# A change to a kernel

A Trainium2 kernel in Tile for eight cores. Each change is traced through the code before it is run; then its result is given, and at the end why.

## The inputs

From the reference program:

~~~python
D_MODEL = 2048
BATCH = 1
SEQ = 512
DEPTH = 1
D_MIX = D_MODEL
ROPE_THETA = 10000.0
RMS_EPS = 1e-6
NEG_INF = -1e30
TINY = 1e-30
Q_BLOCK = 128
WIDTH_A = D_MIX // 2
HEAD_DIM_A = 128
N_HEADS_A = WIDTH_A // HEAD_DIM_A
N_KV_A = 2
GROUP_A = N_HEADS_A // N_KV_A
KV_A = N_KV_A * HEAD_DIM_A
CMP_BLOCK = 32
CMP_STRIDE = 16
CMP_HIDDEN = 256
SEL_BLOCK = 64
SEL_TOPK = 16
SEL_Q_CHUNK = 32
WIN_A = 512
FORCE_SCORE = 1e4
WIDTH_B = D_MIX - WIDTH_A
HEAD_DIM_B = 64
N_HEADS_B = WIDTH_B // HEAD_DIM_B
N_KV_B = 2
GROUP_B = N_HEADS_B // N_KV_B
KV_B = N_KV_B * HEAD_DIM_B
WIN_B = 128
IN_SIZES = (WIDTH_A, KV_A, KV_A, KV_A, KV_A, KV_A, KV_A, WIDTH_A, 3 * N_HEADS_A,
            WIDTH_B, KV_B, KV_B, WIDTH_B)
D_IN = 2 * WIDTH_A + 6 * KV_A + 3 * N_HEADS_A + 2 * WIDTH_B + 2 * KV_B
kernel_name = 'nsa_swa_sink_hybrid_block'
_drawn_inputs = setup_float32
def setup_float32(seed: int = 0) -> dict:
    key = jax.random.key(0)
    ks = jax.random.split(key, 12)
    def nrm(k, shape, scale):
        return jax.random.normal(k, shape, jnp.float32) * scale
    flat_in = CMP_BLOCK * HEAD_DIM_A
    return {
        'x': nrm(ks[0], (BATCH, SEQ, D_MODEL), 1.0),
        'w_in': nrm(ks[1], (DEPTH, D_MODEL, D_IN), D_MODEL ** -0.5),
        'cmp_k_w1': nrm(ks[2], (DEPTH, flat_in, CMP_HIDDEN), flat_in ** -0.5),
        'cmp_k_w2': nrm(ks[3], (DEPTH, CMP_HIDDEN, HEAD_DIM_A), CMP_HIDDEN ** -0.5),
        'cmp_v_w1': nrm(ks[4], (DEPTH, flat_in, CMP_HIDDEN), flat_in ** -0.5),
        'cmp_v_w2': nrm(ks[5], (DEPTH, CMP_HIDDEN, HEAD_DIM_A), CMP_HIDDEN ** -0.5),
        'cmp_k_pos': nrm(ks[6], (DEPTH, CMP_BLOCK, HEAD_DIM_A), 0.1),
        'cmp_v_pos': nrm(ks[7], (DEPTH, CMP_BLOCK, HEAD_DIM_A), 0.1),
        'sinks': nrm(ks[8], (DEPTH, N_HEADS_B), 1.0),
        'w_out': nrm(ks[9], (DEPTH, D_MIX, D_MODEL), D_MIX ** -0.5),
        'norm_g': 1.0 + nrm(ks[10], (DEPTH, D_MODEL), 0.01),
        'final_g': 1.0 + nrm(ks[11], (D_MODEL,), 0.01),
    }
def setup_float32(seed=0):
    import zlib
    import numpy as np
    out = dict(_drawn_inputs(seed))
    spreads = {}
    factors = {'cmp_k_w1': 2.782,
     'cmp_k_w2': 2.803,
     'cmp_k_pos': 8.0,
     'cmp_v_pos': 12.824,
     'sinks': 36.586,
     'norm_g': 8.0,
     'final_g': 33.758}
    for name, (base, spread) in spreads.items():
        noise = np.random.default_rng([zlib.crc32(name.encode()), seed]).standard_normal(out[name].shape)
        drawn = base * np.exp(spread * noise) if base else spread * noise
        out[name] = __import__('jax').numpy.asarray(drawn.astype(out[name].dtype))
    for name, factor in factors.items():
        out[name] = (out[name] * factor).astype(out[name].dtype)
    return out
def setup_inputs():
    return {k: jnp.asarray(v).astype(jnp.bfloat16) for k, v in setup_float32(0).items()}
~~~

## The kernel

This version passes the check below.

~~~python
import contextlib
import numpy as np
import concourse.bass as bass
from concourse import mybir
from concourse.libnrt import PhysicalAddress, get_dma_mask_from_physical, logical_to_physical_core_id
bf = mybir.dt.bfloat16
fh = mybir.dt.float16
f32 = mybir.dt.float32
AF = mybir.ActivationFunctionType
OP = mybir.AluOpType
AX = mybir.AxisListType
RG = [list(range(8))]
NEG = -1e30
def input_shard_spec():
    a = ("core_a", "core_b", "hbm")
    return {
        "cmp_k_w1": (None, a, None),
        "cmp_v_w1": (None, a, None),
        "cmp_k_pos": (None, a, None),
        "cmp_v_pos": (None, a, None),
        "sinks": (None, ("core_a", "core_b")),
        "w_out": (None, None, a),
        "final_g": (a,),
    }
def _tables():
    import ml_dtypes
    tok = np.stack([np.r_[np.arange(0, 128), np.arange(384, 512)],
                    np.r_[np.arange(128, 256), np.arange(256, 384)]])
    inv128 = 10000.0 ** (-np.arange(0, 128, 2) / 128)
    inv64 = 10000.0 ** (-np.arange(0, 64, 2) / 64)
    a128 = np.concatenate([inv128, inv128])[:, None]
    a64 = np.concatenate([inv64] * 4)[:, None]
    tq = np.zeros((2, 128, 4, 256), np.float32)
    for th in range(2):
        t = tok[th][None, :]
        tq[th, :, 0] = np.cos(a128 * t)
        tq[th, :, 1] = np.sin(a128 * t) * np.where(np.arange(128) < 64, 1, -1)[:, None]
        tq[th, :, 2] = np.cos(a64 * t)
        tq[th, :, 3] = np.sin(a64 * t)
    ab = np.zeros((8, 128, 2), np.float32)
    ab[:, :, 0] = 1.0
    ab[2:4, :, 0] = 0.0
    ab[2:4, :, 1] = 1.0
    tkb = np.zeros((8, 128, 2, 2, 32), np.float32)
    tkb[:, :, 0] = 1.0
    for th in range(2):
        for s in range(2):
            t = tok[th][s * 128:(s + 1) * 128][:, None]
            tkb[6 + th, :, 0, s] = np.cos(t * inv64[None])
            tkb[6 + th, :, 1, s] = np.sin(t * inv64[None])
    cm = np.zeros((2, 128, 66), np.float32)
    for th in range(2):
        for s in range(2):
            c = np.arange(32)[None]
            ok = (c * 16 + 31 <= tok[th][s * 128:(s + 1) * 128][:, None]) & (c < 31)
            cm[th, :, s * 32:(s + 1) * 32] = np.where(ok, 0, NEG)
            cm[th, :, 64 + s] = ok.any(1)
    b16 = ml_dtypes.bfloat16
    return (tq.reshape(2, 128, 1024).astype(np.float16), ab, tkb.reshape(8, 128, 128).astype(np.float16), cm.astype(b16))
def kernel(tc, ins, outs):
    nc = tc.nc
    out = outs[0][0].rearrange("(n p) d -> n p d", p=128)
    x = ins["x"][0]
    w_in = ins["w_in"][0]
    tq_d, ab_d, tkb_d, cm_d = [nc.inline_tensor(a, name="ct%d" % n) for n, a in enumerate(_tables())]
    sp, pe, dve, act, pool = nc.sync, nc.tensor, nc.vector, nc.scalar, nc.gpsimd
    vpid = dve.partition_id()
    vg = vpid // 4
    vth = vpid % 2
    ppid = pe.partition_id()
    pth = ppid % 2
    qpid = pool.partition_id()
    qth = qpid % 2
    Dep, Cls, Rsn = mybir.DependencyInfo, mybir.DependencyClass, mybir.DependencyReason
    def nosync(a, b):
        return
    def after(a, b):
        tc.add_manual_dep(a.ins, b.ins.name, Dep(Cls.Sync, Rsn.DATA), reason="gate")
    ET = mybir.EngineType
    with tc.sbuf_pool(name="sb", bufs=1) as sb, tc.sbuf_pool(name="wk", bufs=2) as wk, \
            tc.psum_pool(name="ps", bufs=2) as ps, contextlib.ExitStack() as stack, \
            tc.manual_schedule(engines={ET.PE, ET.DVE, ET.Activation, ET.SP, ET.Pool}):
        def mm_bank(shape, dt=f32):
            return ps.tile(shape, dt, name="mm", tag="mm", bufs=2)
        def ss_bank(shape, dt=f32):
            return ps.tile(shape, dt, name="ss", tag="ss", bufs=2)
        def tt_bank():
            return ps.tile([128, 8, 128], fh, name="tt", tag="tt", bufs=2)
        def tt32_bank(shape):
            return ps.tile(shape, f32, name="tt32", tag="tt", bufs=2)
        cexp = sb.tile([128, 2], f32, name="cexp")
        dve.memset(cexp[:], -0.5)
        ep = sb.tile([128, 2, 8], f32, name="ep")
        dve.memset(ep[:], 1e-6 / 8)
        ep2 = sb.tile([128, 16], f32, name="ep2")
        dve.memset(ep2[:], 1e-6 / 16)
        junk = sb.tile([128, 8], f32, name="junk")
        idt = sb.tile([128, 128], fh, name="idt")
        pm = sb.tile([128, 128], fh, name="pm")
        idh, pm64 = idt[:], pm[:]
        act.activation(junk[:, 0:2], cexp[:], AF.Abs_reciprocal_sqrt)
        gr = sb.tile([16, 128], bf, name="gr")
        gr2 = sb.tile([8, 128], bf, name="gr2")
        pool.dma_start(out=gr[:], in_=ins["norm_g"][0].rearrange("(k p) -> k p", p=128))
        pool.memset(idh, 0.0)
        pool.affine_select(out=idh, in_=idh, compare_op=OP.not_equal, fill=1.0, base=0, pattern=[[-1, 128]], channel_multiplier=1)
        pool.dma_start(out=gr2[0:4], in_=ins["cmp_k_pos"][0])
        pool.dma_start(out=gr2[4:8], in_=ins["cmp_v_pos"][0])
        xt = sb.tile([128, 2, 2048], bf, name="xt", tag="xt", bufs=1)
        xrow = x.rearrange("(n p) d -> n p d", p=128)
        w4 = w_in.rearrange("(k p) n -> p k n", p=128)
        wkk = sb.tile([128, 16, 256], bf, name="wkk", tag="w", bufs=4)
        for arm in tc.SwitchCoreId([ET.SP], n=128):
            par = arm.logical % 2
            rk = arm.logical % 8
            ck = rk // 2 * 256 + rk // 6 * 256 + 1024
            for c in range(0, 2048, 512):
                sp.dma_start(out=xt[:, 0, c:c + 512], in_=xrow[par, :, c:c + 512])
            sp.dma_start(out=xt[:, 1, 0:1024], in_=xrow[3 - par, :, 0:1024])
            sp.dma_start(out=wkk[:, 0:4], in_=w4[:, 0:4, ck:ck + 256])
            sp.dma_start(out=wkk[:, 4:8], in_=w4[:, 4:8, ck:ck + 256])
            sp.dma_start(out=xt[:, 1, 1024:2048], in_=xrow[3 - par, :, 1024:2048])
            for k in range(8, 16, 4):
                sp.dma_start(out=wkk[:, k:k + 4], in_=w4[:, k:k + 4, ck:ck + 256])
        pid = sp.partition_id()
        ci = pid // 2
        th = pid % 2
        def load_w(name, col, parts=1, gate=None, tag="w", bufs=4):
            t = sb.tile([128, 16, 256], bf, name=name, tag=tag, bufs=bufs)
            n = 16 // parts
            for q in range(parts):
                load_part(t, col, q * n, (q + 1) * n, gate if q == 0 else None)
            return t
        def load_part(t, col, k0, k1, gate):
            d = sp.dma_start(out=t[:, k0:k1], in_=w4[:, k0:k1, bass.ds(col, 256)])
            if gate is not None:
                after(d, gate)
        i2 = pid // 4
        i3 = pid // 6
        cv = ci * 512 + i2 * 652 + i3 * 652 + 1792
        wv = sb.tile([128, 16, 256], bf, name="wv", tag="w", bufs=4)
        for q in range(2):
            load_part(wv, cv, 4 * q, 4 * q + 4, None)
        tq = sb.tile([128, 4, 256], fh, name="tq")
        tqv = tq_d.rearrange("v p f -> p v f")[:, bass.ds(th, 1), :].rearrange("p v (a b) -> p (v a) b", a=4)
        sp.dma_start(out=tq[:, 0:2], in_=tqv[:, 0:2])
        ab = sb.tile([128, 2], f32, name="ab")
        sp.dma_start(out=ab[:], in_=ab_d.rearrange("v p f -> p v f")[:, bass.ds(pid, 1), :].rearrange("p v f -> p (v f)"))
        for q in range(2, 4):
            load_part(wv, cv, 4 * q, 4 * q + 4, None)
        tkb = sb.tile([128, 2, 2, 32], fh, name="tkb")
        sp.dma_start(out=tkb[:], in_=tkb_d.rearrange("v p f -> p v f")[:, bass.ds(pid, 1), :].rearrange("p v (a b c) -> p (v a) b c", a=2, b=2))
        wqa = load_w("wqa", ci * 256, 2)
        w1 = sb.tile([128, 2, 4, 256], bf, name="w1")
        vr = sb.tile([128, 8, 2, 128], fh, name="vr")
        kr = sb.tile([128, 8, 256], fh, name="kr")
        hr = sb.tile([128, 8, 128], fh, name="hr")
        yr = [sb.tile([128, 8, 256], bf, name="yr%d" % s) for s in range(2)]
        yb = [sb.tile([128, 8, 256], bf, name="yb%d" % s) for s in range(2)]
        er = [sb.tile([128, 8, 130], f32, name="er%d" % t) for t in range(4)]
        cc = stack.enter_context(tc.collective(replica_groups=RG, shared_outs=[t[:] for t in (kr, vr, hr, *yr, *yb, *er)], sems=11))
        nsem = iter(cc.sems)
        def exchange(dst_ap, src_ap, dst, a2a=False):
            sem = next(nsem)
            if a2a:
                n = cc.remote_dma_broadcast_einops(dst_ap, src_ap, remote_sem=sem, rearrange="R p S f -> S p R f")
            else:
                n = cc.remote_dma_broadcast_einops(dst_ap, src_ap, remote_sem=sem, repeat="R p f -> S p R f")
            cc.wait_inc(sem, n, acquire=[dst[:]])
        wz_ = sb.tile([128, 512], fh, name="wz_")
        dve.memset(wz_[:], 0)
        KB = sb.tile([128, 2, 4, 128], fh, name="KB")
        VB = sb.tile([128, 2, 2, 2, 128], fh, name="VB")
        Pc = sb.tile([128, 4, 128], fh, name="Pc")
        hsv = sb.tile([128, 2, 128], fh, name="hsv")
        KC = sb.tile([128, 2, 2, 33, 4], fh, name="KC")
        mkA = sb.tile([128, 8, 256], fh, name="mkA")
        mkB = sb.tile([128, 8, 256], fh, name="mkB")
        mk = sb.tile([128, 6, 128], bf, name="mk")
        mk1 = sb.tile([128, 4, 128], bf, name="mk1")
        mk0 = sb.tile([128, 3, 256], bf, name="mk0")
        pool.memset(mkA[:, :, 128:256], 0)
        ones = sb.tile([128, 128], fh, name="ones")
        dve.memset(ones[:], 16.0)
        wrm = ps.tile([128, 512], f32, name="oA", tag="oA", bufs=1)
        def warm(n):
            for _ in range(n):
                pe.matmul(wrm[:], wz_[:, 0:128], wz_[:], start=True, stop=True)
        pe.matmul(wrm[:, 0:128], wz_[:, 0:128], wz_[:, bass.ds(pth * 128, 128)], start=True, stop=True)
        warm(1)
        ssq = sb.tile([128, 2, 8], f32, name="ssq")
        rst = sb.tile([128, 2], f32, name="rst")
        hT = sb.tile([128, 16, 2, 128], fh, name="hT")
        hR = sb.tile([128, 16, 2, 128], fh, name="hR")
        rB = sb.tile([128, 2, 128], fh, name="rB")
        gf = sb.tile([128, 16], f32, name="gf")
        pg = ss_bank([128, 16])
        jna = sb.tile([128, 768], bf, name="jna", tag="y0", bufs=1)
        def jn():
            return wk.tile([128, 512], bf, name="jn", bufs=3)
        def msq(s):
            ms = mss[s] = wk.tile([128, 1], f32, name="ms")
            dve.scalar_tensor_tensor(junk[:, 0:8], ssq[:, s], 1.0 / 2048, ep[:, 0], OP.mult, OP.add, accum_out=ms[:])
        def rsq(s):
            act.activation(rst[:, s:s + 1], mss[s][:], AF.Abs_reciprocal_sqrt)
        mss = {}
        def diag(s, eng):
            dg = wk.tile([128, 128], fh, name="dg")
            eng.tensor_scalar(dg[:], idh, rst[:, s:s + 1], None, OP.mult)
            dgs.append(dg)
        mkf = mk[:].rearrange("p a b -> p (a b)")
        def masks_a():
            pool.memset(mk[:, 1], NEG)
            pool.memset(mk[:, 2], 0)
            pool.memset(mk1[:], 0)
            for m in (0, 3, 5):
                pool.affine_select(out=mk[:, m], in_=mk[:, 2], compare_op=OP.is_ge, fill=NEG, base=0, pattern=[[-1, 128]], channel_multiplier=1)
            pool.affine_select(out=mk[:, 4], in_=mk[:, 2], compare_op=OP.is_ge, fill=NEG, base=-1, pattern=[[1, 128]], channel_multiplier=-1)
        def masks_b():
            pool.tensor_copy(mk1[:, 1], mkf[:, bass.ds(qth * 128, 128)])
            pool.tensor_copy(mk1[:, 3], mkf[:, bass.ds(qth * 128 + 256, 128)])
            pool.tensor_copy(mk0[:, 0], mkf[:, bass.ds(qth * 256, 256)])
            pool.tensor_copy(mk0[:, 1], mkf[:, bass.ds(qth * 512, 256)])
            pool.tensor_copy(mk0[:, 2], mkf[:, bass.ds(qth * 128 + 384, 256)])
        dgs = []
        dve.tensor_copy(junk[:, 2:4], wz_[:, bass.ds(vpid // 6, 2)])
        dve.tensor_copy(junk[:, 2:4], wz_[:, bass.ds(vg + vpid % 4, 2)])
        pool.tensor_copy(junk[:, 4:6], wz_[:, bass.ds(qth, 2)])
        pR = ps.tile([128, 3, 128], f32, name="pR", tag="oB", bufs=1)
        def spread(s, eng):
            pe.matmul(pR[:, s], ones[:], dgs[s][:], start=True, stop=True)
            eng(rB[:, s], pR[:, s])
        def norm(s, q, eng):
            eng.tensor_tensor(hT[:, 4 * q:4 * q + 4, s], hR[:, 4 * q:4 * q + 4, s], rB[:, s:s + 1].to_broadcast([128, 4, 128]), OP.mult)
        def sqd(s, a, b, j):
            dve.scalar_tensor_tensor(jn()[:, 0:b - a], xt[:, s, a:b], 1.0, xt[:, s, a:b], OP.mult, OP.mult, accum_out=ssq[:, s, j:j + 1])
        def sqa(s, a, b, j):
            act.activation(jn()[:, 0:b - a], xt[:, s, a:b], AF.Square, accum_out=ssq[:, s, j:j + 1])
        dve.memset(ssq[:], 0)
        sqp = wk.tile([128, 2, 512], bf, name="tz", bufs=2)
        sqp2 = wk.tile([128, 256], bf, name="tz", bufs=2)
        pT = {}
        def tgroup(s, q):
            p = pT[s, q] = ((ss_bank, mm_bank, tt32_bank, tt32_bank), (ss_bank, mm_bank, ss_bank, tt32_bank))[s][q]([128, 4, 128])
            for k in range(4):
                kk = q * 4 + k
                pe.matmul(p[:, k], xt[:, s, kk * 128:(kk + 1) * 128], idh, start=True, stop=True)
        def evac(s, q, on_dve, parts=1, mid=None):
            p = pT[s, q]
            if on_dve:
                n = 4 // parts
                for a in range(0, 4, n):
                    dve.tensor_tensor(hR[:, q * 4 + a:q * 4 + a + n, s], p[:, a:a + n], gf[:, q * 4 + a:q * 4 + a + n].unsqueeze(2).to_broadcast([128, n, 128]), OP.mult)
            else:
                for k in range(4):
                    kk = q * 4 + k
                    if k == 2 and mid:
                        mid()
                    act.activation(hR[:, kk, s], p[:, k], AF.Copy, scale=gf[:, kk:kk + 1])
        def kpart(k0, k1):
            for k in range(k0, k1):
                for c in range(2):
                    pe.matmul(pk[:, c], wkk[:, k, c * 128:(c + 1) * 128], hR[:, k].rearrange("p s t -> p (s t)"), start=False, stop=(k == 15 and c == 1))
        tgroup(0, 0)
        pe.matmul(pg[:], gr[:], idh[0:16, 0:16], start=True, stop=True)
        tgroup(0, 1)
        tgroup(0, 2)
        tgroup(0, 3)
        for q in range(4):
            sqd(0, q * 512, q * 512 + 256, 2 * q)
            sqa(0, q * 512 + 256, q * 512 + 512, 2 * q + 1)
            if q == 1:
                dve.tensor_scalar(gf[:], pg[:], 1.0 / 16, None, OP.mult)
        evac(0, 0, True, 2)
        msq(0)
        evac(0, 1, False, 1, lambda: rsq(0))
        for c in range(2):
            pool.tensor_tensor(sqp[:, c], xt[:, 1, c * 512:c * 512 + 512], xt[:, 1, c * 512:c * 512 + 512], OP.mult)
        pool.tensor_tensor(sqp2[:], xt[:, 1, 1024:1280], xt[:, 1, 1024:1280], OP.mult)
        tgroup(1, 0)
        tgroup(1, 1)
        evac(1, 0, True, 2)
        diag(0, dve)
        evac(0, 2, True)
        evac(1, 1, False)
        pk = ps.tile([128, 2, 256], f32, name="pk", tag="oA", bufs=1)
        def kslot(st, k0, k1):
            for k in range(k0, k1):
                for c in range(2):
                    pe.matmul(pk[:, c, st * 128:st * 128 + 128], wkk[:, k, c * 128:(c + 1) * 128], hR[:, k, st], start=(k == 0 and c == 0 and st == 0), stop=False)
        kslot(0, 0, 4)
        kslot(1, 0, 4)
        spread(0, act.copy)
        kslot(0, 4, 8)
        tgroup(1, 2)
        tgroup(1, 3)
        kslot(1, 4, 8)
        pe.matmul(pR[:, 2, 0:8], gr2[:], idh[0:8, 0:8], start=True, stop=True)
        evac(0, 3, False)
        for c in range(2):
            dve.tensor_scalar(jn()[:], sqp[:, c], 1.0, 0.0, OP.mult, OP.add, accum_out=ssq[:, 1, c:c + 1])
        evac(1, 2, True)
        evac(1, 3, True)
        for q in range(3):
            norm(0, q, pool)
        dve.tensor_scalar(jn()[:, 0:256], sqp2[:], 1.0, 0.0, OP.mult, OP.add, accum_out=ssq[:, 1, 2:3])
        act.activation(jna[:], xt[:, 1, 1280:2048], AF.Square, accum_out=ssq[:, 1, 3:4])
        kslot(0, 8, 12)
        kslot(1, 8, 12)
        msq(1)
        rsq(1)
        norm(0, 3, dve)
        diag(1, dve)
        kpart(12, 15)
        spread(1, act.copy)
        kpart(15, 16)
        def unit_chunk(p, w, c, k0, k1, last=None):
            m = None
            for k in range(k0, k1):
                m = pe.matmul(p[:, c], w[:, k, c * 128:(c + 1) * 128], hT[:, k].rearrange("p s t -> p (s t)"), start=(k == 0), stop=(k == 15))
                if k == 0 and last is not None:
                    nosync(m, last)
            return m
        def unit(w):
            p = mm_bank([128, 2, 256])
            unit_chunk(p, w, 1, 0, 16, unit_chunk(p, w, 0, 0, 16))
            return p
        def rope_raw(p, scale):
            raw = wk.tile([128, 512], fh, name="raw")
            act.activation(raw[:], p[:].rearrange("p c t -> p (c t)"), AF.Copy, scale=scale)
            return raw
        def rope_mul(raw, cos, sin):
            rv = raw[:].rearrange("p (c t) -> p c t", c=2)
            t1 = wk.tile([128, 2, 256], fh, name="t1")
            t2 = wk.tile([128, 2, 256], fh, name="t2")
            dve.tensor_tensor(t1[:], rv, cos.unsqueeze(1).to_broadcast([128, 2, 256]), OP.mult)
            dve.tensor_tensor(t2[:], rv, sin.unsqueeze(1).to_broadcast([128, 2, 256]), OP.mult)
            return t1, t2
        def rope_dve(p, cos, sin, dst):
            raw = wk.tile([128, 512], fh, name="raw")
            rv = raw[:].rearrange("p (c t) -> p c t", c=2)
            dve.tensor_tensor(rv, p[:], rB[:].rearrange("p s t -> p (s t)").unsqueeze(1).to_broadcast([128, 2, 256]), OP.mult)
            t1 = wk.tile([128, 2, 256], fh, name="t1")
            t2 = wk.tile([128, 2, 256], fh, name="t2")
            dve.tensor_tensor(t1[:], rv, cos.unsqueeze(1).to_broadcast([128, 2, 256]), OP.mult)
            for a, b in ((0, 64), (64, 0)):
                dve.tensor_tensor(t2[a:a + 64], rv[b:b + 64], sin[b:b + 64].unsqueeze(1).to_broadcast([64, 2, 256]), OP.mult)
            return dve.tensor_tensor(dst[:], t1[:], t2[:], OP.add)
        def rope_rot(t, pm, dst):
            pr = ss_bank([128, 512])
            pe.matmul(pr[:], idh, t[0][:].rearrange("p c t -> p (c t)"), start=True, stop=False)
            pe.matmul(pr[:], pm, t[1][:].rearrange("p c t -> p (c t)"), start=False, stop=True)
            return act.copy(dst[:].rearrange("p c t -> p (c t)"), pr[:])
        mineV = sb.tile([128, 2, 4, 2, 128], fh, name="mineV")
        mineK = sb.tile([128, 2, 256], fh, name="mineK")
        pv = mm_bank([128, 2, 256])
        def vpart(s, k0, k1):
            for k in range(k0, k1):
                pe.matmul(pv[:, s], hT[:, k, s], wv[:, k], start=(k == 0 and s == 0), stop=(k == 15 and s == 1))
        vpart(0, 0, 8)
        norm(1, 0, dve)
        norm(1, 1, dve)
        tk = sb.tile([128, 2, 256], fh, name="tk")
        pool.tensor_scalar(tk[:, 0], tq[:, 0], ab[:, 0:1], ab[:, 1:2], OP.mult, OP.add)
        pool.tensor_scalar(tk[:, 1], tq[:, 1], ab[:, 0:1], 1.0, OP.mult, OP.mult)
        norm(1, 2, pool)
        masks_a()
        rope_dve(pk, tk[:, 0], tk[:, 1], mineK)
        norm(1, 3, dve)
        vpart(1, 0, 8)
        for s in range(2):
            vpart(s, 8, 16)
        for d in range(2):
            gK = act.copy(mkA[:, 4 * d:4 * d + 4, 0:128].rearrange("p j (b l) -> p j b l", l=4), mineK[:].rearrange("p c t -> p (c t)").rearrange("p (b j l) -> p j b l", j=4, l=4))
        dve.tensor_copy(mkB[:].rearrange("p (g j) t -> p g j t", g=2), mineK[:].unsqueeze(2).to_broadcast([128, 2, 4, 256]))
        act.activation(junk[:, 0:2], ep[:, 0, 0:2], AF.Tanh)
        semK = next(nsem)
        for arm in tc.SwitchCoreId([ET.Pool], n=256):
            nK = cc.remote_dma_broadcast_einops(kr[:], (mkB if arm.logical % 8 > 3 else mkA)[:], remote_sem=semK, rearrange="R p S f -> S p R f")
        cc.wait_inc(semK, nK, acquire=[kr[:]])
        wqb = sb.tile([128, 16, 256], bf, name="wqb", tag="w", bufs=4)
        for q in range(4):
            load_part(wqb, ci * 256 + 3608, 4 * q, 4 * q + 4, gK if q == 1 else None)
        masks_b()
        pv4 = pv[:].rearrange("p s (b d) -> p s b d", d=64)
        pvc = pv[:, :, 0:128].rearrange("p s (c d) -> p s c d", d=32)
        mvf = mineV[:, :, 0].rearrange("p g s (a d) -> p s g a d", d=64)
        tc_ = sb.tile([128, 2, 4, 32], f32, name="tc_")
        ts_ = sb.tile([128, 2, 4, 32], f32, name="ts_")
        rb = sb.tile([128, 2, 6, 32], fh, name="rb")
        dve.tensor_tensor(tc_[:], pvc, tkb[:, 0].unsqueeze(2).to_broadcast([128, 2, 4, 32]), OP.mult)
        dve.tensor_tensor(ts_[:], pvc, tkb[:, 1].unsqueeze(2).to_broadcast([128, 2, 4, 32]), OP.mult)
        act.copy(mvf[:, :, 1, 1], pv4[:, :, 3])
        act.copy(rb[:, :, 4:6].rearrange("p s c d -> p s (c d)"), pv4[:, :, 2])
        vf = vpid // 6
        rbf = rb[:].rearrange("p s c d -> p s (c d)")
        dve.tensor_tensor(rb[:, :, 0:4:2], tc_[:, :, 0:4:2], ts_[:, :, 1:4:2], OP.subtract)
        dve.tensor_tensor(rb[:, :, 1:4:2], tc_[:, :, 1:4:2], ts_[:, :, 0:4:2], OP.add)
        act.copy(mvf[:, :, 0, 0], rb[:, :, 0:2].rearrange("p s c d -> p s (c d)"))
        dve.tensor_copy(mvf[:, :, 0, 1], rbf[:, :, bass.ds(vf * 64 + 64, 64)])
        dve.tensor_copy(mvf[:, :, 1, 0], rbf[:, :, bass.ds(128 - vf * 64, 64)])
        mv8 = mineV[:].rearrange("p g j s f -> p g j (s f)")
        gV = dve.tensor_copy(mv8[:, :, 1:4], mv8[:, :, 0:1].to_broadcast([128, 2, 3, 256]))
        exchange(vr[:].rearrange("p r s f -> p r (s f)"), mv8.rearrange("p g j f -> p (g j) f"), vr, True)
        for kv, n in enumerate(("cmp_k_w1", "cmp_v_w1")):
            d = sp.dma_start(out=w1[:, kv], in_=ins[n][0].rearrange("(l d) h -> d l h", d=128))
            if not kv:
                after(d, gV)
        pool.memset(KB[:], 0)
        pool.memset(VB[:], 0)
        pool.memset(Pc[:], 0)
        pool.memset(hsv[:], 0)
        pool.memset(pm64, 0)
        pmv = pm64.rearrange("p (a b c) -> p a b c", a=2, b=2)
        for b in range(2):
            pool.affine_select(out=pmv[:, :, b], in_=pmv[:, :, b], compare_op=OP.not_equal, fill=2.0 * b - 1.0, base=32 * b - 32, pattern=[[-64, 2], [-1, 32]], channel_multiplier=1)
        for t in range(3):
            pool.memset(er[t][:], 0)
        sp.dma_start(out=tq[:, 2:4], in_=tqv[:, 2:4])
        snk = sb.tile([128, 4], bf, name="snk")
        sp.dma_start(out=snk[:], in_=ins["sinks"][0:1, :].to_broadcast([128, 4]))
        krv = kr[:, :, 0:128].rearrange("p (i h) f -> p i h f", h=2)
        KCt = KC[:, :, :, 0:32].rearrange("p i g (t x) l -> p i g t (x l)", x=8)
        tsl = [slice(0, 4, 3), slice(1, 3)]
        mlr = sb.tile([128, 2, 4, 2, 32], fh, name="mlr")
        SA, SB = 128 ** -0.5, 0.125
        qa = sb.tile([128, 2, 256], fh, name="qa")
        def qa_head(c, p, k0, k1):
            for k in range(k0, k1):
                pe.matmul(p[:], wqa[:, k, c * 128:(c + 1) * 128], hT[:, k].rearrange("p s t -> p (s t)"), start=(k == 0), stop=(k == 15))
        def qa_raw(c, p):
            raw = wk.tile([128, 256], fh, name="qraw")
            act.activation(raw[:], p[:], AF.Copy, scale=SA)
            return raw
        def qa_rope(c, raw):
            t1 = wk.tile([128, 256], fh, name="qt1")
            t2 = wk.tile([128, 256], fh, name="qt2")
            dve.tensor_tensor(t1[:], raw[:], tq[:, 0], OP.mult)
            for a, b in ((0, 64), (64, 0)):
                dve.tensor_tensor(t2[a:a + 64], raw[b:b + 64], tq[b:b + 64, 1], OP.mult)
            dve.tensor_tensor(qa[:, c], t1[:], t2[:], OP.add)
        pq = [mm_bank([128, 256]), ss_bank([128, 256])]
        qa_head(0, pq[0], 0, 8)
        qa_head(1, pq[1], 0, 8)
        qa_head(0, pq[0], 8, 16)
        qr0 = qa_raw(0, pq[0])
        qa_head(1, pq[1], 8, 16)
        qr1 = qa_raw(1, pq[1])
        qa_rope(0, qr0)
        for kv in range(2):
            for h in range(2):
                dve.tensor_copy(KCt[:, kv, :, tsl[h]], krv[:, kv, h].rearrange("p (g s x) -> p g s x", g=2, s=2))
        qb = sb.tile([128, 2, 256], fh, name="qb")
        pqb = mm_bank([128, 2, 256])
        unit_chunk(pqb, wqb, 0, 0, 6)
        wza = sb.tile([128, 16, 256], bf, name="wza", tag="w", bufs=4)
        load_part(wza, ci * 256 + 2560, 0, 8, None)
        load_part(wza, ci * 256 + 2560, 8, 12, None)
        nm = sb.tile([128, 2, 2, 2], f32, name="nm")
        sums = sb.tile([128, 2, 2, 2], f32, name="sums")
        sc = sb.tile([128, 2, 2, 2], f32, name="sc")
        PA = [sb.tile([128, 2, 2, 256], fh, name="PA0"), sb.tile([128, 2, 2, 512], fh, name="PA1")]
        qsl = [slice(0, 128), slice(128, 256)]
        sp1 = {}
        def neg_masked(p, mask, init, acc):
            t = wk.tile([128, 512], f32, name="st", bufs=5)[:, 0:p.shape[-1]]
            dve.tensor_tensor_reduce(out=t, in0=p, in1=mask, scale=-1.0, scalar=init, op0=OP.add, op1=OP.min, accum_out=acc)
            return t
        def s1a(h, br):
            p = ss_bank([128, 4, 128])
            pe.matmul(p[:].rearrange("p (r s) x -> p r (s x)", r=2), qa[:, h, qsl[1]], kr[:, 4 + 2 * br:6 + 2 * br], start=True, stop=True)
            sp1[h, br] = neg_masked(p[:].rearrange("p a b -> p (a b)"), mk1[:].rearrange("p a b -> p (a b)"), 3e38, nm[:, 1, h, br:br + 1])
        def e1a(h, br):
            act.activation(PA[1][:, h, br], sp1[h, br], AF.Exp, bias=nm[:, 1, h, br:br + 1], scale=-1.0, accum_out=sums[:, 1, h, br:br + 1])
        def s0a_mm(h):
            p = ss_bank([128, 2, 256])
            for br in range(2):
                pe.matmul(p[:, br].rearrange("p (r x) -> p r x", r=2), qa[:, h, qsl[0]], kr[:, 4 + 2 * br:6 + 2 * br, 0:128], start=True, stop=True)
            return p
        def s0a(h, between=(), p=None):
            p = s0a_mm(h) if p is None else p
            ts = []
            for br in range(2):
                ts.append(neg_masked(p[:, br], mk0[:, 0], 3e38, nm[:, 0, h, br:br + 1]))
                for f in between[br:br + 1]:
                    f()
            for br in range(2):
                act.activation(PA[0][:, h, br], ts[br], AF.Exp, bias=nm[:, 0, h, br:br + 1], scale=-1.0, accum_out=sums[:, 0, h, br:br + 1])
        PB = [sb.tile([128, 4, 256], fh, name="PB%d" % s) for s in range(2)]
        nmb = sb.tile([128, 2, 4], f32, name="nmb")
        smb = sb.tile([128, 2, 4], f32, name="smb")
        es = sb.tile([128, 2, 4], f32, name="es")
        KBf = KB[:].rearrange("p e a b -> p e (a b)")
        spb = {}
        def sB(s, pr_, between=()):
            pb = ss_bank([128, 2, 256])
            for e in range(2):
                hh = 2 * pr_ + e
                if s == 0:
                    pe.matmul(pb[:, e].rearrange("p (r x) -> p r x", r=2), qb[:, pr_, qsl[0]], KB[:, e, 0:4:2], start=True, stop=True)
                else:
                    pe.matmul(pb[:, e, 0:128], qb[:, pr_, qsl[1]], KBf[:, e, bass.ds(pth * 128 + 128, 128)], start=True, stop=True)
                    pe.matmul(pb[:, e, 128:256], qb[:, pr_, qsl[1]], KB[:, e, 3], start=True, stop=True)
            for e in range(2):
                hh = 2 * pr_ + e
                spb[s, hh] = neg_masked(pb[:, e], mk0[:, 1 + s], nsk[:, hh:hh + 1], nmb[:, s, hh:hh + 1])
                for f in between[e:e + 1]:
                    f()
        def eB(s, pr_):
            for e in range(2):
                hh = 2 * pr_ + e
                act.activation(PB[s][:, hh], spb[s, hh], AF.Exp, bias=nmb[:, s, hh:hh + 1], scale=-1.0, accum_out=smb[:, s, hh:hh + 1])
        def sB_sink(s):
            dve.tensor_tensor(es[:, s], nmb[:, s], nsk[:], OP.subtract)
            act.activation(es[:, s], es[:, s], AF.Exp)
        def p_mini_a(s, hs):
            todo = [lambda: dve.tensor_scalar(sc[:, s, hs], sums[:, s, hs], 1e-30, None, OP.max),
                    lambda: dve.reciprocal(sc[:, s, hs], sc[:, s, hs]),
                    lambda: dve.tensor_tensor(sc[:, s, hs], sc[:, s, hs], gth[:, s, hs, 1:3], OP.mult)]
            return todo
        def p_mul_a(s, hs, e):
            for h in range(hs.start, hs.stop):
                for br in range(2):
                    e.tensor_scalar(PA[s][:, h, br], PA[s][:, h, br], sc[:, s, h, br:br + 1], 1.0, OP.mult, OP.mult)
        def p_scale_a(s, hs, e=dve):
            for f in p_mini_a(s, hs):
                f()
            p_mul_a(s, hs, e)
        rb16 = sb.tile([128, 2, 4], fh, name="rb16")
        def b_inv(s):
            dve.scalar_tensor_tensor(smb[:, s], smb[:, s], 1e-30, es[:, s], OP.max, OP.add)
            with nc.allow_low_precision(reason="probabilities are fp16"):
                dve.reciprocal(rb16[:, s], smb[:, s])
            pool.tensor_copy(rbx[:, s], rb16[:, s].unsqueeze(2).to_broadcast([128, 4, 64]))
        rbx = sb.tile([128, 2, 4, 64], fh, name="rbx")
        Rp = {}
        def b_spread(s):
            Rp[s] = ss_bank([128, 2, 128])
            for pr_ in range(2):
                pe.matmul(Rp[s][:, pr_], rbx[:, s, 2 * pr_:2 * pr_ + 2].rearrange("p a b -> p (a b)"), idh, start=True, stop=True)
        def b_fold(s):
            dve.scalar_tensor_tensor(zs[s][:, 2:4], Rp[s][:], 0.5, zs[s][:, 2:4], OP.mult, OP.mult)
        PAT = [sb.tile([128, 8, 128], fh, name="PAT0"), sb.tile([128, 2, 8, 128], fh, name="PAT1")]
        PBT = [sb.tile([128, 8, 128], fh, name="PBT%d" % s) for s in range(2)]
        PcT = sb.tile([128, 4, 128], fh, name="PcT")
        def t1a(h, eng):
            pt = tt_bank()
            for br in range(2):
                for b in range(4):
                    pe.transpose(pt[:, br * 4 + b], PA[1][:, h, br, b * 128:(b + 1) * 128], idh)
            eng(PAT[1][:, h], pt[:])
        def t0a(eng):
            pt = tt_bank()
            for h in range(2):
                for br in range(2):
                    for b in range(2):
                        pe.transpose(pt[:, h * 4 + br * 2 + b], PA[0][:, h, br, b * 128:(b + 1) * 128], idh)
            eng(PAT[0][:], pt[:])
        def tB(s, eng):
            pt = tt_bank()
            for hh in range(4):
                for b in range(2):
                    pe.transpose(pt[:, hh * 2 + b], PB[s][:, hh, b * 128:(b + 1) * 128], idh)
            if eng is None:
                return pt
            eng(PBT[s][:], pt[:])
        o, ob = [None, None], [None, None]
        def pvA(s, h):
            prs = []
            for br in range(2):
                for b in range(4 if s else 2):
                    prs.append((vr[:, 2 * br + b // 2, b % 2] if s else vr[:, 2 * br + b, 0], PAT[1][:, h, br * 4 + b] if s else PAT[0][:, h * 4 + br * 2 + b]))
            prs.append((vc[:], PcT[:, s * 2 + h]))
            for j, (l, r) in enumerate(prs):
                pe.matmul(o[s][:, h], l, r, start=(j == 0), stop=(j == len(prs) - 1))
        def pvB(s, pr_):
            for j in range(4):
                pe.matmul(ob[s][:, 2 + pr_], VB[:, j // 2, s, j % 2], PBT[s][:, (2 * pr_ + j // 2) * 2 + j % 2], start=(j == 0), stop=(j == 3))
        pz = [None, None]
        zs = [sb.tile([128, 4, 128], bf, name="zs%d" % s) for s in range(2)]
        def zpair(s, k0):
            if k0 == 0:
                pz[s] = [mm_bank([128, 4, 128])] * 4
            for c in range(2):
                for k in range(k0, k0 + 8):
                    pe.matmul(pz[s][c][:, c], wza[:, k, c * 128:c * 128 + 128], hT[:, k, s], start=(k == 0 and c == 0), stop=(k == 15 and c == 1))
        def zc(s, c):
            if c == 0:
                pz[s] = [mm_bank([128, 4, 128])] * 4
            if s == 0 and c == 2:
                pz[s] = pz[s][:2] + [mm_bank([128, 4, 128])] * 2
            w = wza if c < 2 else wzb
            for k in range(16):
                pe.matmul(pz[s][c][:, c], w[:, k, (c % 2) * 128:(c % 2) * 128 + 128], hT[:, k, s], start=(k == 0), stop=(k == 15))
        tzs = {}
        def zmul(s, c0, c1):
            dve.scalar_tensor_tensor(zs[s][:, c0:c1], tzs[s][:, c0:c1], 1.0, pz[s][c0][:, c0:c1], OP.add, OP.mult)
        def zfin(s, c0, c1, mul=True):
            tz = tzs[s] = wk.tile([128, 4, 128], f32, name="tz", bufs=2)
            act.activation(tz[:, c0:c1], pz[s][c0][:, c0:c1], AF.Tanh, scale=0.5)
            if mul:
                zmul(s, c0, c1)
        y = [sb.tile([128, 4, 128], bf, name="y%d" % s, tag="y%d" % s, bufs=1) for s in range(2)]
        def ymul(s, c0, c1, dst):
            dve.tensor_tensor(y[s][:, c0:c1], (ob if c0 else o)[s][:, c0:c1], zs[s][:, c0:c1], OP.mult)
            exchange(dst[:], y[s][:, c0:c1].rearrange("p a b -> p (a b)"), dst)
        qa_rope(1, qr1)
        s1a(0, 0)
        e1a(0, 0)
        s1a(0, 1)
        e1a(0, 1)
        unit_chunk(pqb, wqb, 0, 6, 15)
        for kv in range(2):
            dve.tensor_copy(mlr[:, kv, :, :, 31], pR[:, 2, 4 * kv:4 * kv + 4].unsqueeze(2).to_broadcast([128, 4, 2]))
        for kv in range(2):
            for g in range(2):
                src = KC[:, kv, g, bass.ds(vg, 31)].rearrange("p c l -> p l c")
                dve.tensor_copy(mlr[:, kv, :, g, 0:31], src)
        gt = sb.tile([128, 2, 2, 3], f32, name="gt")
        vrf = vr[:].rearrange("p r s f -> p (r s f)")
        for s in range(2):
            dve.tensor_copy(gt[:, s].rearrange("p a b -> p (a b)"), vrf[:, bass.ds((vpid % 2) * 256 + ((vpid % 4) // 2) * 6 - vg * 116 + (1024 + 116 + s * 128), 6)])
        kbr = sb.tile([128, 4, 2, 64], fh, name="kbr")
        dve.tensor_copy(kbr[:], vr[:, 6:8].rearrange("p r s f -> p (r s) f")[:, :, 0:64].unsqueeze(2).to_broadcast([128, 4, 2, 64]))
        gth = sb.tile([128, 2, 2, 3], f32, name="gth")
        act.activation(gth[:], gt[:], AF.Tanh, scale=0.5)
        nsk = sb.tile([128, 4], f32, name="nsk")
        pool.tensor_scalar(nsk[:], snk[:], -1.0, None, OP.mult)
        pool.tensor_scalar(gth[:], gth[:], 1.0, 0.25, OP.add, OP.mult)
        s1a(1, 0)
        e1a(1, 0)
        unit_chunk(pqb, wqb, 0, 15, 16)
        unit_chunk(pqb, wqb, 1, 0, 4)
        s1a(1, 1)
        unit_chunk(pqb, wqb, 1, 4, 8)
        pkb = tt_bank()
        for t in range(4):
            pe.transpose(pkb[:, t], kbr[:, t].rearrange("p a b -> p (a b)"), idh)
        ph = ps.tile([128, 4, 64], f32, name="ph", tag="oB", bufs=1)
        for kv in range(2):
            for ht in range(2):
                for l in range(4):
                    pe.matmul(ph[:, kv * 2 + ht], w1[:, kv, l, ht * 128:(ht + 1) * 128], mlr[:, kv, l].rearrange("p a b -> p (a b)"), start=(l == 0), stop=(l == 3))
        mineH = sb.tile([128, 2, 4, 128], fh, name="mineH")
        for g in range(2):
            if g:
                load_part(wza, ci * 256 + 2560, 12, 16, gH)
            gH = act.copy(mineH[:, g].rearrange("p j (a b) -> p j a b", b=32), ph[:, :, g * 32:g * 32 + 32].unsqueeze(1).to_broadcast([128, 4, 4, 32]))
        exchange(hr[:], mineH[:].rearrange("p g j f -> p (g j) f"), hr, True)
        pool.memset(er[3][:], 0)
        wzb = load_w("wzb", ci * 256 + 4888, 2, gate=gH, tag="xt", bufs=1)
        cm = sb.tile([128, 66], bf, name="cm")
        sp.dma_start(out=cm[:], in_=cm_d.rearrange("v p f -> p v f")[:, bass.ds(th, 1), :].rearrange("p v f -> p (v f)"))
        w2 = sb.tile([128, 2, 2, 128], bf, name="w2")
        for kv, n in enumerate(("cmp_k_w2", "cmp_v_w2")):
            sp.dma_start(out=w2[:, kv], in_=ins[n][0].rearrange("(t p) d -> p t d", p=128))
        wo = sb.tile([128, 16, 256], bf, name="wo", tag="w", bufs=4)
        sp.dma_start(out=wo[:], in_=ins["w_out"][0].rearrange("(k p) n -> p k n", p=128))
        xres = sb.tile([128, 4, 256], bf, name="xres")
        sp.dma_start(out=xres[:], in_=x.rearrange("(n p) d -> p n d", p=128)[:, :, bass.ds(pid * 256, 256)])
        fg = sb.tile([128, 256], bf, name="fg")
        sp.dma_start(out=fg[:], in_=ins["final_g"][None, :].to_broadcast([128, 256]))
        h4 = sb.tile([128, 6, 128], f32, name="h4")
        hsum = sb.tile([128, 4, 32], f32, name="hsum")
        hb = sb.tile([128, 4, 32], f32, name="hb")
        pool.tensor_tensor(h4[:, 0:4], hr[:, 0:4], hr[:, 4:8], OP.add)
        pool.tensor_tensor(h4[:, 4:6], h4[:, 0:2], h4[:, 2:4], OP.add)
        pool.tensor_tensor(hsum[:].rearrange("p a b -> p (a b)"), h4[:, 4], h4[:, 5], OP.add)
        pool.tensor_tensor(hb[:], hsum[:], hsum[:, :, 31:32].to_broadcast([128, 4, 32]), OP.add)
        p_scale_a(1, slice(0, 1))
        dve.tensor_copy(KB[64:128, 1], pkb[64:128, 0:4])
        unit_chunk(pqb, wqb, 1, 8, 16)
        e1a(1, 1)
        qraw = rope_raw(pqb, SB)
        s0a(0)
        rt = rope_mul(qraw, tq[:, 2], tq[:, 3])
        act.copy(KB[0:64, 0], pkb[0:64, 0:4])
        t1a(0, dve.tensor_copy)
        zpair(1, 0)
        ps0 = s0a_mm(1)
        rope_rot(rt, pm64, qb)
        mini = p_mini_a(1, slice(1, 2))
        mini[0]()
        s0a(1, mini[1:], ps0)
        p_mul_a(1, slice(1, 2), pool)
        zpair(1, 8)
        sB(1, 0)
        eB(1, 0)
        htn = sb.tile([128, 4, 32], f32, name="htn")
        act.activation(htn[:], hb[:], AF.Tanh, scale=0.5)
        hsk = sb.tile([128, 2, 32], fh, name="hsk")
        pool.tensor_scalar(htn[:], htn[:], 0.5, 0.5, OP.mult, OP.add)
        pool.tensor_tensor(hsk[:], htn[:, 0:2], hb[:, 0:2], OP.mult)
        pool.tensor_tensor(hsv[:, :, 0:31], htn[:, 2:4, 0:31], hb[:, 2:4, 0:31], OP.mult)
        pool.tensor_tensor(gth[:, :, :, 0], gth[:, :, :, 0], cm[:, 64:66].unsqueeze(2).to_broadcast([128, 2, 2]), OP.mult)
        mini = p_mini_a(0, slice(0, 2))
        mini[0]()
        sB(1, 1, mini[1:])
        p_mul_a(0, slice(0, 2), pool)
        zc(0, 0)
        eB(1, 1)
        sB(0, 0)
        sB_sink(1)
        eB(0, 0)
        t1a(1, dve.tensor_copy)
        for e in range(2):
            pool.tensor_copy(VB[:, e, 0, :, e * 64:e * 64 + 64], vr[:, 6:8, 0, 64:128])
            pool.tensor_copy(VB[:, e, 1, 0, e * 64:e * 64 + 64], vrf[:, bass.ds(qth * 128 + (6 * 256 + 128 + 64), 64)])
            pool.tensor_copy(VB[:, e, 1, 1, e * 64:e * 64 + 64], vr[:, 7, 1, 64:128])
        zc(1, 2)
        pkc = ps.tile([128, 160], f32, name="pkc", tag="oB", bufs=1)
        for ht in range(2):
            pe.matmul(pkc[:, 0:32], w2[:, 0, ht], hsk[:, ht], start=(ht == 0), stop=(ht == 1))
        for ht in range(2):
            pe.matmul(pkc[:, 32:160], hsv[:, ht], w2[:, 1, ht], start=(ht == 0), stop=(ht == 1))
        kvc = sb.tile([128, 160], fh, name="kvc")
        dve.tensor_copy(kvc[:], pkc[:])
        kc, vc = kvc[:, 0:32], kvc[:, 32:160]
        sB(0, 1)
        ptb = tB(1, None)
        pcs = ps.tile([128, 4, 32], f32, name="pcs", tag="oA", bufs=1)
        for s in range(2):
            for h in range(2):
                pe.matmul(pcs[:, s * 2 + h], qa[:, h, qsl[s]], kc[:], start=True, stop=False)
                pe.matmul(pcs[:, s * 2 + h], idh, cm[:, s * 32:s * 32 + 32], start=False, stop=True)
        nmc = sb.tile([128, 4], f32, name="nmc")
        smc = sb.tile([128, 4], f32, name="smc")
        dve.tensor_reduce(nmc[:], pcs[:], AX.X, OP.max, negate=True)
        for j in range(4):
            act.activation(Pc[:, j, 0:32], pcs[:, j], AF.Exp, bias=nmc[:, j:j + 1], accum_out=smc[:, j:j + 1])
        b_inv(1)
        sB_sink(0)
        dve.tensor_copy(PBT[1][:], ptb[:])
        dve.tensor_scalar(smc[:], smc[:], 1e-30, None, OP.max)
        dve.reciprocal(smc[:], smc[:])
        dve.tensor_tensor(smc[:], smc[:], gth[:, :, :, 0].rearrange("p a b -> p (a b)"), OP.mult)
        dve.tensor_tensor(Pc[:, :, 0:32], Pc[:, :, 0:32], smc[:].unsqueeze(2).to_broadcast([128, 4, 32]), OP.mult)
        zc(1, 3)
        zfin(1, 0, 4, False)
        eB(0, 1)
        t0a(act.copy)
        zc(0, 1)
        zmul(1, 0, 4)
        b_spread(1)
        pt = tt_bank()
        for j in range(4):
            pe.transpose(pt[:, j], Pc[:, j], idh)
        dve.tensor_copy(PcT[:], pt[:, 0:4])
        ob[1] = ps.tile([128, 4, 128], f32, name="ob1", tag="oB", bufs=1)
        o[1] = ps.tile([128, 4, 128], f32, name="o1", tag="oA", bufs=1)
        pvB(1, 0)
        pvB(1, 1)
        pvA(1, 0)
        pvA(1, 1)
        b_fold(1)
        ymul(1, 2, 4, yb[1])
        tB(0, act.copy)
        b_inv(0)
        ymul(1, 0, 2, yr[1])
        zc(0, 2)
        zfin(0, 0, 2)
        b_spread(0)
        o[0] = ps.tile([128, 4, 128], f32, name="o0", tag="oB", bufs=1)
        pvA(0, 0)
        pvA(0, 1)
        ymul(0, 0, 2, yr[0])
        zc(0, 3)
        ob[0] = ps.tile([128, 4, 128], f32, name="ob0", tag="oA", bufs=1)
        pvB(0, 0)
        pvB(0, 1)
        zfin(0, 2, 4)
        b_fold(0)
        ymul(0, 2, 4, yb[0])
        def oproj_last(t, mid):
            for c, (a, b) in enumerate(((0, 192), (192, 256))):
                p = (mm_bank, ss_bank)[c]([128, b - a])
                pe.matmul(p[:], idh, xres[:, t, a:b], start=True, stop=False)
                for part in range(2):
                    for j in range(8):
                        q, i = j // 4, j % 4
                        pe.matmul(p[:], (yb if part else yr)[0][:, 2 * i + t, q * 128:q * 128 + 128], wo[:, part * 8 + 2 * i + q, a:b],
                                  start=False, stop=(part == 1 and j == 7))
                if not c:
                    mid()
                jk = wk.tile([128, 192], bf, name="jkh", bufs=2)
                act.activation(jk[:, 0:b - a], p[:], AF.Square, accum_out=er[t][:, 0, 128 + c:129 + c])
                dve.tensor_tensor(er[t][:, 0, a // 2:b // 2].bitcast(bf), p[:], fg[:, a:b], OP.mult)
        def fin_mine(t, p, mid=None):
            rs = wk.tile([128, 256], f32, name="rs", bufs=2)
            dve.tensor_tensor(rs[:], p[:], xres[:, t], OP.add)
            jk = wk.tile([128, 256], bf, name="jk", bufs=2)
            act.activation(jk[:], rs[:], AF.Square, accum_out=er[t][:, 0, 128:129])
            if mid:
                mid()
            dve.tensor_tensor(er[t][:, 0, 0:128].bitcast(bf), rs[:], fg[:], OP.mult)
        def gather0(t):
            sem = next(nsem)
            for arm in tc.SwitchCoreId([ET.Pool], n=256):
                r, base = arm.logical % 8, arm.logical - arm.logical % 8
                par = arm.node_id_4 & 1
                phys = [logical_to_physical_core_id(base + q, par, trn_type="TRN2") for q in range(8)]
                masks = [get_dma_mask_from_physical(q, phys[0]) for q in phys]
                pa = PhysicalAddress.from_phys(phys[0], node_id=arm.node_id_4)
                if r:
                    cc.remote_dma(er[t][:, r], er[t][:, 0], remote_sem=sem, pid=pa.pnc, routing_id=pa.rid, dma_engine_mask=masks[r])
                else:
                    cc.wait_inc(sem, sum(bin(m).count("1") for m in masks[1:]), acquire=[er[t][:]])
        frs, obs, obw = {}, {}, {}
        def fin_a(t):
            fs = wk.tile([128, 1], f32, name="fs")
            jf = wk.tile([128, 8, 2], f32, name="jf")
            dve.scalar_tensor_tensor(jf[:], er[t][:, :, 128:130], 1.0 / 2048, ep2[:].rearrange("p (a b) -> p a b", b=2), OP.mult, OP.add, accum_out=fs[:])
            fr = frs[t] = sb.tile([128, 1], f32, name="fr%d" % t)
            act.activation(fr[:], fs[:], AF.Abs_reciprocal_sqrt)
        def fin_b(t, q, n):
            if t % 2 not in obw:
                obw[t % 2] = sb.tile([128, 2, 8, 256], bf, name="obw%d" % (t % 2), tag="w", bufs=4)
            ob = obs[t] = obw[t % 2][:, t // 2]
            dve.tensor_scalar(ob[:, q:q + n], er[t][:, q:q + n, 0:128].bitcast(bf), frs[t][:], None, OP.mult)
        def fin_c(t, cuts=(0, 4, 8)):
            for arm in tc.SwitchCoreId([ET.SP], n=256):
                if arm.logical % 8 == 0:
                    for a, b in zip(cuts, cuts[1:]):
                        sp.dma_start(out=out[t][:, a * 256:b * 256], in_=obs[t][:, a:b].rearrange("p r f -> p (r f)"))
        pt4 = {}
        def oproj(t, part):
            sl, th_ = (1, 0 if t == 3 else 1) if t > 1 else (0, t)
            first = part == (1 if sl else 0)
            if first:
                pt4[t] = (ss_bank, tt32_bank, mm_bank, ss_bank)[t]([128, 256])
            for j in range(8):
                c, i = j // 4, j % 4
                pe.matmul(pt4[t][:], (yb if part else yr)[sl][:, 2 * i + th_, c * 128:c * 128 + 128], wo[:, part * 8 + 2 * i + c],
                          start=(first and j == 0), stop=(not first and j == 7))
        act.activation(junk[:, 0:2], ep[:, 0, 0:2], AF.Abs_reciprocal_sqrt)
        oproj(3, 1)
        oproj(3, 0)
        fin_mine(3, pt4[3])
        gather0(3)
        oproj(2, 1)
        oproj(2, 0)
        fin_mine(2, pt4[2])
        gather0(2)
        oproj(0, 0)
        oproj(0, 1)
        fin_a(3)
        fin_b(3, 0, 4)
        fin_mine(0, pt4[0])
        gather0(0)
        fin_b(3, 4, 4)
        fin_c(3)
        fin_a(2)
        oproj_last(1, lambda: fin_b(2, 0, 4))
        gather0(1)
        fin_b(2, 4, 4)
        fin_c(2)
        fin_a(0)
        fin_b(0, 0, 4)
        fin_b(0, 4, 4)
        fin_c(0)
        fin_a(1)
        fin_b(1, 0, 2)
        act.activation(obs[1][:, 7], er[1][:, 7, 0:128].bitcast(bf), AF.Copy, scale=frs[1][:])
        fin_b(1, 2, 2)
        fin_b(1, 4, 3)
        fin_c(1, (0, 2, 4, 8))
~~~

## The check

Each version is built for the chip and then run in the instruction-level simulator with its race detector on. The run must end, and the outputs must be finite and agree with the reference within bounds. A version can fail by a data race, a semaphore race, a deadlock, NaN or inf, wrong values, a read of memory that it has not written, or a refusal by the build. The simulator fills memory that was never written with NaN and refuses most reads of bytes that still belong to an earlier tile. Tile gives a tile its slot at its first write; tiles of one tag take their slots in the order in which the code first writes them, while other ready work may be reordered; a deadlock over slots is found when the kernel is built.

## Change 1, to the kernel above

~~~diff
--- before.py
+++ after.py
@@ -169,7 +169,7 @@
             cc.wait_inc(sem, n, acquire=[dst[:]])
         wz_ = sb.tile([128, 512], fh, name="wz_")
         dve.memset(wz_[:], 0)
-        KB = sb.tile([128, 2, 4, 128], fh, name="KB")
+        KB = sb.tile([128, 5, 128], fh, name="KB")
         VB = sb.tile([128, 2, 2, 2, 128], fh, name="VB")
         Pc = sb.tile([128, 4, 128], fh, name="Pc")
         hsv = sb.tile([128, 2, 128], fh, name="hsv")
@@ -292,10 +292,10 @@
         kslot(1, 0, 4)
         spread(0, act.copy)
         kslot(0, 4, 8)
+        kslot(1, 4, 6)
         tgroup(1, 2)
         tgroup(1, 3)
-        kslot(1, 4, 8)
-        pe.matmul(pR[:, 2, 0:8], gr2[:], idh[0:8, 0:8], start=True, stop=True)
+        kslot(1, 6, 8)
         evac(0, 3, False)
         for c in range(2):
             dve.tensor_scalar(jn()[:], sqp[:, c], 1.0, 0.0, OP.mult, OP.add, accum_out=ssq[:, 1, c:c + 1])
@@ -406,7 +406,6 @@
             d = sp.dma_start(out=w1[:, kv], in_=ins[n][0].rearrange("(l d) h -> d l h", d=128))
             if not kv:
                 after(d, gV)
-        pool.memset(KB[:], 0)
         pool.memset(VB[:], 0)
         pool.memset(Pc[:], 0)
         pool.memset(hsv[:], 0)
@@ -490,17 +489,16 @@
         nmb = sb.tile([128, 2, 4], f32, name="nmb")
         smb = sb.tile([128, 2, 4], f32, name="smb")
         es = sb.tile([128, 2, 4], f32, name="es")
-        KBf = KB[:].rearrange("p e a b -> p e (a b)")
         spb = {}
         def sB(s, pr_, between=()):
             pb = ss_bank([128, 2, 256])
             for e in range(2):
                 hh = 2 * pr_ + e
                 if s == 0:
-                    pe.matmul(pb[:, e].rearrange("p (r x) -> p r x", r=2), qb[:, pr_, qsl[0]], KB[:, e, 0:4:2], start=True, stop=True)
+                    pe.matmul(pb[:, e].rearrange("p (r x) -> p r x", r=2), qb[e * 64:e * 64 + 64, pr_, qsl[0]], KB[e * 64:e * 64 + 64, 0:4:2], start=True, stop=True)
                 else:
-                    pe.matmul(pb[:, e, 0:128], qb[:, pr_, qsl[1]], KBf[:, e, bass.ds(pth * 128 + 128, 128)], start=True, stop=True)
-                    pe.matmul(pb[:, e, 128:256], qb[:, pr_, qsl[1]], KB[:, e, 3], start=True, stop=True)
+                    pe.matmul(pb[:, e, 0:128], qb[e * 64:e * 64 + 64, pr_, qsl[1]], KB[e * 64:e * 64 + 64, 4], start=True, stop=True)
+                    pe.matmul(pb[:, e, 128:256], qb[e * 64:e * 64 + 64, pr_, qsl[1]], KB[e * 64:e * 64 + 64, 3], start=True, stop=True)
             for e in range(2):
                 hh = 2 * pr_ + e
                 spb[s, hh] = neg_masked(pb[:, e], mk0[:, 1 + s], nsk[:, hh:hh + 1], nmb[:, s, hh:hh + 1])
@@ -581,8 +579,8 @@
         def zpair(s, k0):
             if k0 == 0:
                 pz[s] = [mm_bank([128, 4, 128])] * 4
-            for c in range(2):
-                for k in range(k0, k0 + 8):
+            for c, h in ((0, 0), (1, 0), (0, 4), (1, 4)):
+                for k in range(k0 + h, k0 + h + 4):
                     pe.matmul(pz[s][c][:, c], wza[:, k, c * 128:c * 128 + 128], hT[:, k, s], start=(k == 0 and c == 0), stop=(k == 15 and c == 1))
         def zc(s, c):
             if c == 0:
@@ -627,6 +625,7 @@
         nsk = sb.tile([128, 4], f32, name="nsk")
         pool.tensor_scalar(nsk[:], snk[:], -1.0, None, OP.mult)
         pool.tensor_scalar(gth[:], gth[:], 1.0, 0.25, OP.add, OP.mult)
+        pe.matmul(pR[:, 2, 0:8], gr2[:], idh[0:8, 0:8], start=True, stop=True)
         s1a(1, 0)
         e1a(1, 0)
         unit_chunk(pqb, wqb, 0, 15, 16)
@@ -668,13 +667,13 @@
         pool.tensor_tensor(hsum[:].rearrange("p a b -> p (a b)"), h4[:, 4], h4[:, 5], OP.add)
         pool.tensor_tensor(hb[:], hsum[:], hsum[:, :, 31:32].to_broadcast([128, 4, 32]), OP.add)
         p_scale_a(1, slice(0, 1))
-        dve.tensor_copy(KB[64:128, 1], pkb[64:128, 0:4])
+        dve.tensor_copy(KB[:, 0:4], pkb[:, 0:4])
+        dve.tensor_copy(KB[:, 4], pkb[:].rearrange("p a b -> p (a b)")[:, bass.ds(vth * 128 + 128, 128)])
         unit_chunk(pqb, wqb, 1, 8, 16)
         e1a(1, 1)
         qraw = rope_raw(pqb, SB)
         s0a(0)
         rt = rope_mul(qraw, tq[:, 2], tq[:, 3])
-        act.copy(KB[0:64, 0], pkb[0:64, 0:4])
         t1a(0, dve.tensor_copy)
         zpair(1, 0)
         ps0 = s0a_mm(1)
~~~

### Trace

1. The hunks, in order.
- KB: `[128, 2, 4, 128]` becomes `[128, 5, 128]` fh, 2048 to 1280 bytes per partition.
- Norm phase: `kslot(1, 4, 8)` splits into (4, 6) before the two tgroups and (6, 8) after; `pe.matmul(pR[:, 2, 0:8], gr2[:], ...)` leaves this place.
- `pool.memset(KB[:], 0)` is removed.
- `KBf` is removed; `sB` contracts over 64 partitions, `e * 64` to `e * 64 + 64`, for both qb and KB, into the one-bank tile pb of tag ss.
- `zpair`: loop order becomes c0 k0..3, c1 k0..3, c0 k4..7, c1 k4..7, tag mm.
- The pR matmul reappears after `pool.tensor_scalar(gth[:], ...)`, tag oB.
- KB is filled by two DVE copies from pkb, tag tt; the ACT copy is removed.

2. KB shape and readers. Do all readers agree with the new shape? The s=0 read is `KB[e * 64:e * 64 + 64, 0:4:2]`, blocks 0 and 2, 64 partitions by 2 by 128. The s=1 reads are blocks 4 and 3. Blocks 0..3 come from `dve.tensor_copy(KB[:, 0:4], pkb[:, 0:4])`, block 4 from the dynamic copy. Every byte read has a writer, so the removed memset leaves no hole. No other printed line names KB or KBf.

3. Block 4 index. The old line chose `bass.ds(pth * 128 + 128, 128)`: block 1 for th 0, block 2 for th 1. The new one is `bass.ds(vth * 128 + 128, 128)` on pkb flattened to 1024; `vth = vpid % 2`. The columns are 128..255 or 256..383, inside the four transposed blocks. The values match.

4. Do both partition halves of pkb hold the key? `kbr` is `[128, 4, 2, 64]` with the 64 key values broadcast over the pair, so the transpose of (a b) puts the key in rows 0..63 and again in 64..127. The old e=0 read used rows 0..63 with zeros elsewhere, e=1 rows 64..127 with zeros elsewhere. A 64-row contraction gives the same sums. The operands start at partition 0 or 64, both on tile boundaries, and both operands agree.

5. Bank use by those tiles. pb is `[128, 2, 256]` f32, 2048 bytes, one bank. For s=0 the e=0 matmul occupies rows 0..63 and the e=1 matmul rows 64..127, writing columns 0..255 and 256..511 of that one bank on all four quadrants. The Trainium skill's PSUM page states that different row tiles may not access one bank at the same time, and that two such writes raise PSUM_COLLISION. Nothing between the two matmuls is a wait; both sit back to back on TensorE, where queue order is all there is. For s=1, two e=0 matmuls precede two e=1 matmuls, so the boundary e=0 to e=1 has the same shape. This one stays open as a possible bank conflict; the printed code does not show whether the check models row-tile concurrency.

6. `kslot(1, 4, 6)`: are hR[:, 4..5, 1] written? `evac(1, 1, False)` covers kk 4..7 for s=1 and is issued before. start is false there, since start needs k==0, c==0 and st==0; the first matmul `kslot(0, 0, 4)` cleared the bank, and later columns overwrite on clear bits, then accumulate. k=4, 5 then 6, 7: each once. ACT reaches evac(1, 1) without needing tgroup(1, 2), so PE does not wait in a circle.

7. `zpair(1, 0)`: first trip c=0, k=0 has start true; c=1, k=0 has start false and finds its columns' bits cleared, so it overwrites. Middle trip c=0, k=4..7 accumulates. In `zpair(1, 8)` the last trip is c=1, k=15 with stop true, still last in order. All 16 k per c are covered once.

8. The moved pR matmul. Who reads pR[:, 2, 0:8], and when? The reader is
`dve.tensor_copy(mlr[:, kv, :, :, 31], pR[:, 2, 4 * kv:4 * kv + 4]...)`
for kv 0 and 1, placed after `unit_chunk(pqb, wqb, 0, 6, 15)`. After it come the KC copies, gt, kbr, gth, nsk, `pool.tensor_scalar(gth[:], ...)`, and only then the new place of the matmul. So the reader precedes the writer in the code. Dependencies are taken in traced order: the copy has no earlier writer for columns 256..263 of that bank, and the later matmul becomes a write after a read, waiting for the copy.

9. Does any other line fill those columns earlier? pR is `[128, 3, 128]` f32. `spread(0, ...)` writes `pR[:, 0]`, `spread(1, ...)` writes `pR[:, 1]`; each writes 128 columns of its own. Their start clears written-bits over the bank but writes no data in columns 256..263. pR is the first tile of tag oB, with bufs=1; ph, pkc, ob1 and o0 come later. Nothing earlier in the kernel writes pR[:, 2]. So kv=0 reads columns 256..259 and kv=1 columns 260..263, all never written and, in the simulator, NaN.

10. Could it be harmless? mlr column 31 feeds the ph matmuls as one moving column per g; it goes through mineH and hr into `hsum[:, :, 31:32]`, which is added to every column of hb. The value is live on all cores. A NaN there would reach hsk, kc, Pc and the outputs. No schedule helps: the manual schedule covers PE and DVE, and even a reordering must keep the matmul behind the copy.

11. Slot chain for oB: ph is first written after the moved matmul on PE and waits for pR's accessors, the DVE copies and that matmul. All can finish, so there is no cycle. gr2 was loaded early in full, rows 0..3 and 4..7, so the matmul's own operands are written.

12. Weighing. The kslot, zpair and KB contents hold up. Two faults remain: the possible row-tile bank conflict in `sB`, met later, and the certain read of pR[:, 2, 0:8] before its only writer, met at the mlr copies on every schedule. The forecast is a read of never-written PSUM, which would otherwise show as NaN further on.

Verdict before the run: it reads memory that it has not written, or goes out of bounds (chance of passing: 3 in 100).

### Result

The version read memory that it had not written, or went out of bounds.

~~~text
concourse.bass_interp.WorkerFailure: Worker process crashed during simulation: 1 (exit code 1), 2 (exit code 1), 3 (exit code 1), 4 (exit code 1), 5 (exit code 1), 6 (exit code 1), 7 (exit code 1), 8 (exit code 1)
Worker 1 raised RuntimeError: Attempt to read data for psum tensor pR_1473 (id: 3) accessed memory that's uninitialized
(The other workers' errors are in this exception's `raised`, and on stderr.)
~~~

## Why change 1 failed

Another version passed the same check. Against the failing version:

~~~diff
--- before.py
+++ after.py
@@ -491,17 +491,16 @@
         es = sb.tile([128, 2, 4], f32, name="es")
         spb = {}
         def sB(s, pr_, between=()):
-            pb = ss_bank([128, 2, 256])
+            pb = [ss_bank([128, 256]) for _ in range(2)]
+            for e in range(2):
+                if s == 0:
+                    pe.matmul(pb[e][:].rearrange("p (r x) -> p r x", r=2), qb[e * 64:e * 64 + 64, pr_, qsl[0]], KB[e * 64:e * 64 + 64, 0:4:2], start=True, stop=True)
+                else:
+                    pe.matmul(pb[e][:, 0:128], qb[e * 64:e * 64 + 64, pr_, qsl[1]], KB[e * 64:e * 64 + 64, 4], start=True, stop=True)
+                    pe.matmul(pb[e][:, 128:256], qb[e * 64:e * 64 + 64, pr_, qsl[1]], KB[e * 64:e * 64 + 64, 3], start=True, stop=True)
             for e in range(2):
                 hh = 2 * pr_ + e
-                if s == 0:
-                    pe.matmul(pb[:, e].rearrange("p (r x) -> p r x", r=2), qb[e * 64:e * 64 + 64, pr_, qsl[0]], KB[e * 64:e * 64 + 64, 0:4:2], start=True, stop=True)
-                else:
-                    pe.matmul(pb[:, e, 0:128], qb[e * 64:e * 64 + 64, pr_, qsl[1]], KB[e * 64:e * 64 + 64, 4], start=True, stop=True)
-                    pe.matmul(pb[:, e, 128:256], qb[e * 64:e * 64 + 64, pr_, qsl[1]], KB[e * 64:e * 64 + 64, 3], start=True, stop=True)
-            for e in range(2):
-                hh = 2 * pr_ + e
-                spb[s, hh] = neg_masked(pb[:, e], mk0[:, 1 + s], nsk[:, hh:hh + 1], nmb[:, s, hh:hh + 1])
+                spb[s, hh] = neg_masked(pb[e][:], mk0[:, 1 + s], nsk[:, hh:hh + 1], nmb[:, s, hh:hh + 1])
                 for f in between[e:e + 1]:
                     f()
         def eB(s, pr_):
@@ -608,6 +607,7 @@
         s1a(0, 1)
         e1a(0, 1)
         unit_chunk(pqb, wqb, 0, 6, 15)
+        pe.matmul(pR[:, 2, 0:8], gr2[:], idh[0:8, 0:8], start=True, stop=True)
         for kv in range(2):
             dve.tensor_copy(mlr[:, kv, :, :, 31], pR[:, 2, 4 * kv:4 * kv + 4].unsqueeze(2).to_broadcast([128, 4, 2]))
         for kv in range(2):
@@ -625,7 +625,6 @@
         nsk = sb.tile([128, 4], f32, name="nsk")
         pool.tensor_scalar(nsk[:], snk[:], -1.0, None, OP.mult)
         pool.tensor_scalar(gth[:], gth[:], 1.0, 0.25, OP.add, OP.mult)
-        pe.matmul(pR[:, 2, 0:8], gr2[:], idh[0:8, 0:8], start=True, stop=True)
         s1a(1, 0)
         e1a(1, 0)
         unit_chunk(pqb, wqb, 0, 15, 16)
~~~

The message names the PSUM tensor `pR` and says uninitialized memory of it was read. `pR` is `[128, 3, 128]`, and the two `spread` calls write only `pR[:, 0]` and `pR[:, 1]`, each read back after its own matmul. Block 2 has one writer, `pe.matmul(pR[:, 2, 0:8], gr2[:], idh[0:8, 0:8], ...)`.

The change moved that matmul to after `pool.tensor_scalar(gth[:], ...)`. The readers, `dve.tensor_copy(mlr[:, kv, :, :, 31], pR[:, 2, 4 * kv:4 * kv + 4]...)`, stand earlier. They read columns 256..259 and 260..263 before any write, and the matmul then only follows them as a write after a read. The message names no instruction, but blocks 0 and 1 are read only after their own matmuls and no other line reads block 2, so the `mlr` copies are the reader.

The deciding rule is that dependencies are taken in the order in which the code issues the accesses: a reader traced before its only writer gets no dependency on it. The original kernel had the matmul after `kslot(1, 4, 8)`, ahead of the copies.

The repair puts it directly before the copies and drops the late one; this cures it. On the chip the values would be wrong: the Trainium skill's PSUM page says nothing resets the data between executes within a process, so stale values (zeros for the first kernel of a fresh process) would enter `mlr` as position terms (not run).

The trace in hindsight. The forecast was right, and by the real cause. Step 8 decided it by placing the `mlr` copies ahead of the moved matmul; step 9 closed it by finding no other writer of `pR[:, 2]`. 

The result bears out step 9's finding that no earlier line writes the block. It does not settle step 5's bank doubt: the run ended on the `pR` read. The passing version does not have that second fault, since `pb` is now two `ss_bank([128, 256])` tiles, one per `e`, hence two banks. By the PSUM page the shared bank would be a hazard on the chip; whether the simulator objects was not run.

To carry over. When a matmul that writes one block of a PSUM tile is moved later, find every read of that block and check that the write still precedes it in the code. Writes to the tile's other blocks do not initialise it.
